# A change to a kernel

A Trainium2 kernel in raw Bass. Each change is traced through the code before it is run; then its result is given, and at the end why.

## The inputs

From the reference program:

~~~python
D_MODEL = 2048
BATCH = 1
SEQ = 128
DEPTH = 2
DEC_BATCH = 1
DEC_SEQ = 128
PAST_LEN = 128
GRID_W = 64
N_MIXERS = 2
NA_HEADS = 16
NA_HEAD_DIM = D_MODEL // NA_HEADS
NA_WIN_ROWS = 8
NA_WIN_COLS = 16
GLA_HEADS = 4
GLA_KEY_DIM = D_MODEL // 2
GLA_VAL_DIM = D_MODEL
GLA_DK = GLA_KEY_DIM // GLA_HEADS
GLA_DV = GLA_VAL_DIM // GLA_HEADS
GLA_GATE_RANK = 16
GLA_GATE_NORM = 16.0
GLA_CHUNK = 64
D_FF = 4 * D_MODEL
ROPE_THETA = 10000.0
EPS = 1e-6
ATTN_Q_BLOCK = 128
N_NA_LAYERS = (DEPTH + 1) // 2
N_GLA_LAYERS = DEPTH // 2
NEG_INF = -1e30
kernel_name = 'hybrid_natten_gla_diffusion_step'
_drawn_inputs = setup_inputs
def setup_inputs(seed: int = 0) -> dict:
    key = jax.random.key(seed)
    ks = jax.random.split(key, 24)
    nrm = lambda k, shape, s: jax.random.normal(k, shape, jnp.float32) * s
    d = D_MODEL
    return {
        'x_prompt': nrm(ks[0], (BATCH, SEQ, d), 1.0),
        'x_sample': nrm(ks[1], (DEC_BATCH, DEC_SEQ, d), 1.0),
        'cache_na_k': nrm(ks[2], (DEC_BATCH, N_NA_LAYERS, NA_HEADS, PAST_LEN, NA_HEAD_DIM), 1.0),
        'cache_na_v': nrm(ks[3], (DEC_BATCH, N_NA_LAYERS, NA_HEADS, PAST_LEN, NA_HEAD_DIM), 1.0),
        'state_gla': nrm(ks[4], (DEC_BATCH, N_GLA_LAYERS, 2, GLA_HEADS, GLA_DK, GLA_DV), 1.0),
        'c': nrm(ks[5], (DEC_BATCH, d), 1.0),
        'c_ctx': nrm(ks[6], (d,), 1.0),
        'w_ada': nrm(ks[7], (DEPTH, d, 6 * d), 0.5 * d ** -0.5),
        'b_ada': nrm(ks[8], (DEPTH, 6 * d), 0.01),
        'norm_g': 1.0 + nrm(ks[9], (DEPTH, 4, d), 0.01),
        'w_qkv_na': nrm(ks[10], (N_NA_LAYERS, d, 3 * d), d ** -0.5),
        'w_o_na': nrm(ks[11], (N_NA_LAYERS, d, d), d ** -0.5),
        'rpb_na': nrm(ks[12], (N_NA_LAYERS, NA_HEADS, 2 * NA_WIN_ROWS - 1, 2 * NA_WIN_COLS - 1), 0.1),
        'w_qkvg_gla': nrm(ks[13], (N_GLA_LAYERS, d, 2 * GLA_KEY_DIM + 2 * GLA_VAL_DIM), d ** -0.5),
        'w_a1_gla': nrm(ks[14], (N_GLA_LAYERS, 2, d, GLA_GATE_RANK), d ** -0.5),
        'w_a2_gla': nrm(ks[15], (N_GLA_LAYERS, 2, GLA_GATE_RANK, GLA_KEY_DIM), GLA_GATE_RANK ** -0.5),
        'b_a_gla': nrm(ks[16], (N_GLA_LAYERS, 2, GLA_KEY_DIM), 0.1),
        'g_head_gla': 1.0 + nrm(ks[17], (N_GLA_LAYERS, GLA_DV), 0.01),
        'w_o_gla': nrm(ks[18], (N_GLA_LAYERS, GLA_VAL_DIM, d), GLA_VAL_DIM ** -0.5),
        'w1_mlp': nrm(ks[19], (DEPTH, d, D_FF), d ** -0.5),
        'w2_mlp': nrm(ks[20], (DEPTH, D_FF, d), D_FF ** -0.5),
    }
def setup_inputs(seed=0):
    import zlib
    import numpy as np
    out = dict(_drawn_inputs(seed))
    spreads = {}
    factors = {'state_gla': 15.741,
     'norm_g': 3.66,
     'rpb_na': 4.019,
     'g_head_gla': 64.0,
     'cache_na_k': 8.0,
     'cache_na_v': 8.0}
    for name, (base, spread) in spreads.items():
        noise = np.random.default_rng([zlib.crc32(name.encode()), seed]).standard_normal(out[name].shape)
        drawn = base * np.exp(spread * noise) if base else spread * noise
        out[name] = __import__('jax').numpy.asarray(drawn.astype(out[name].dtype))
    for name, factor in factors.items():
        out[name] = (out[name] * factor).astype(out[name].dtype)
    return out
~~~

## The kernel

This version passes the check below. Parts that the changes do not touch are left out, as marked.

~~~python
import concourse.bass as bass
from concourse import mybir
from contextlib import ExitStack
import numpy as np
P = 128
D = 2048
KC = D // P
TOK = 128
T2 = 2 * TOK
FF = 4 * D
HID_GROUPS = FF // D
ADA = 6 * D
UNIT_ROWS = 1024
UKC = UNIT_ROWS // P
UC = 256
UNIT = UKC * UC
NA_H = 16
DH = 128
GRID_W = 64
WIN_COLS = 16
LINE = 2 * GRID_W - 1
N_DR = 3
GLA_H = 4
DK = 256
DV = 512
KEY = GLA_H * DK
CHUNK = 64
RANK = 16
EPS = 1e-6
NA_SCALE = DH ** -0.5
# ... lines 31 to 33 left out
ADA_BLOCKS = ADA // P
# ... lines 35 to 47 left out
    after = [same & (s > t), same & (s < t)]
# ... lines 49 to 57 left out
def build_program(nc, x_prompt, x_sample, cache_na_k, cache_na_v, state_gla, c, c_ctx, w_ada, b_ada, norm_g,
# ... lines 59 to 66 left out
    AX = mybir.AxisListType
    ds = bass.ds
    ctx = ExitStack()
    with ctx:
# ... lines 71 to 73 left out
        def sem(name):
            if name not in sems:
                sems[name] = ctx.enter_context(nc.semaphore(name))
            return sems[name]
        with nc.sbuf_tensor("HID", [P, KC, 2 * T2], f32r) as HID:
            pass
        SCR = sb("SCR", [P, 3 * KC * T2])
        with nc.sbuf_tensor("HM", [P, KC, 2 * T2], f32r) as HM:
            pass
        TMP = sb("TMP", [P, 2 * KC * T2])
        X = sb("X", [P, KC, T2])
        RAW = sb("RAW", [P, 2, UNIT])
        with nc.sbuf_tensor("GLA_A", [P, 4, UNIT], f32) as GLA_A:
            pass
        WHI = sb("WHI", [P, 4, UNIT], f32r)
        with nc.sbuf_tensor("GLA_B", [P, 4, UNIT], f32) as GLA_B:
            pass
        WLO = sb("WLO", [P, 4, UNIT], f32r)
        ADW = sb("ADW", [P, 2, UNIT])
        CB = sb("CB", [P, 2048])
        BASE = sb("BASE", [P, P + 2])
        ONES = sb("ONES", [P, P])
        MODT = sb("MODT", [P, 2 * ADA_BLOCKS, 2])
# ... lines 97 to 100 left out
        GAIN = sb("GAIN", [P, KC, 2])
        EPSC = sb("EPSC", [P, 1])
        ONEC = sb("ONEC", [P, 1])
        IDENT = BASE[:, 0:P]
        SEL = BASE[:, P:P + 2]
        S4 = KC * T2
        SQ = SCR[:, 0:S4].rearrange("p (c t) -> p c t", c=KC)
        PART = SCR[:, S4:S4 + 4 * T2].rearrange("p (g t) -> p g t", g=4)
        STD = SCR[:, S4 + 4 * T2:S4 + 5 * T2]
        RSTD = SCR[:, S4 + 5 * T2:S4 + 6 * T2]
# ... lines 111 to 127 stand in the diff
        MLP_SLABS = 2 * HID_GROUPS * D // UC
        M_QKV1 = M_MLP0 + MLP_SLABS
        M_WO1 = M_QKV1 + 3 * D // UC
        M_MLP1 = M_WO1 + D // UC
# ... lines 132 to 139 stand in the diff
        assert A_END == 2 * ADA // UC
        raw_in = [sem("raw_in0"), sem("raw_in1")]
        hi_done = sem("hi_done")
        lo_done = sem("lo_done")
        unit0_used = sem("unit0_used")
# ... lines 145 to 150 stand in the diff
        sel_done = sem("sel_done")
        mod_done = sem("mod_done")
        relu_done = sem("relu_done")
        square_done = sem("square_done")
        hid_hi = sem("hid_hi")
# ... lines 156 to 162 left out
        xn_ready = sem("xn_ready")
        mod_x = sem("mod_x")
        hm_hi = sem("hm_hi")
        y_zero = sem("y_zero")
        MAIN = psum[0:4]
# ... lines 168 to 274 stand in the diff
                tt(HM[:, q, T2:2 * T2], QK[:, q, :], HM[:, q, 0:T2].bitcast(f32), ALU.subtract).then_inc(h_ready, 1)
        def attention_pool(pool):
            pool.wait_ge(bank_free, 4 + 2 * M_WO0)
# ... lines 278 to 295 stand in the diff
        KG = SCR[:, S4 // 2:S4].rearrange("p (s n) -> p s n", s=2)
        QKG = SCR[:, 0:S4].rearrange("p (x s n) -> p x s n", x=2, s=2)
        VG = SCR[:, S4:2 * S4].rearrange("p (s n) -> p s n", s=2)
        GG = SCR[:, 2 * S4:3 * S4].rearrange("p (s n) -> p s n", s=2)
        A1 = SCR[:, 2 * S4:2 * S4 + KC * 64].rearrange("p (c n) -> p c n", c=KC)
        ROT = SCR[:, 2 * S4:3 * S4].rearrange("p (x r h n) -> p x r h n", x=2, r=4, h=2 * GLA_H)
# ... lines 302 to 349 left out
        def gla_tensor(pe):
            mm, turn = nc.tensor.matmul, nc.tensor.transpose
# ... lines 352 to 418 left out
            def head(i, last=False):
                gates_and_turns(i, 1)
                inner(i, 0)
                gate_sums(i, 1)
                outer(i, 0)
                if not last:
                    gates_and_turns(i + 1, 0)
                inner(i, 1)
                if not last:
                    gate_sums(i + 1, 0)
                outer(i, 1)
# ... lines 430 to 471 left out
            def head(i, last=False):
                gates(i, 1)
                decays(i, 1)
                square_o(i, 0)
                if not last:
                    gates(i + 1, 0)
                    decays(i + 1, 0)
                square_o(i, 1)
# ... lines 480 to 606 left out
        def gla_pool(pool):
            tt = nc.gpsimd.tensor_tensor
# ... lines 609 to 647 left out
            for i in range(GLA_H):
                for t in range(2):
# ... lines 650 to 652 left out
                    tt(g, g, EG, ALU.mult).then_inc(sem("gla_sig_used"), 1)
                    pool.wait_ge(sem("gla_sig_used"), n)
                    tt(g, g, GHEAD, ALU.mult).then_inc(sem("gla_gg"), 1)
                    if t == 1:
# ... lines 657 to 661 left out
                        pool.sem_inc(final_free, 1)
# ... lines 663 to 666 left out
            nc.gpsimd.memset(SCR[:, 2 * S4:3 * S4], 0.0).then_inc(y_zero, 1)
        block = ctx.enter_context(nc.Block())
        @block.sync
        def _(sp):
            def load_slab(m, w, row, col):
                for u in range(2):
                    sp.wait_ge(lo_done, m * 2 + u + 1)
                    src = w[ds(row + u * UNIT_ROWS, UNIT_ROWS), ds(col, UC)].rearrange("(c p) n -> p c n", p=P)
                    sp.dma_start(RAW[:, u, :].rearrange("p (c n) -> p c n", c=UKC), src).then_inc(raw_in[u], 16)
            def load_ada(a, layer, col):
                for u in range(2):
                    sp.wait_ge(ada0_used if u == 0 else ada_done, a + 1)
                    src = w_ada[layer, u * UNIT_ROWS:(u + 1) * UNIT_ROWS, ds(col, UC)] \
                        .rearrange("(c p) n -> p c n", p=P)
                    sp.dma_start(ADW[:, u, :].rearrange("p (c n) -> p c n", c=UKC), src).then_inc(ada_in[u], 16)
            def stream(m, bodies, w, row, ada, a=0, layer=0, a_first=0):
                with sp.Fori(0, bodies) as i:
                    for s in range(2):
                        load_slab(i * 2 + (m + s), w, row, i * (2 * UC) + s * UC)
# ... lines 686 to 702 stand in the diff
                        with sp.Fori(0, NB) as i:
                            for s in range(2):
                                mm = g * (4 * NB) + i * 2 + (m + 2 * NB * half + s)
                                if half == 0:
                                    load_slab(mm, w, 0, g * D + i * (2 * UC) + s * UC)
# ... lines 708 to 716 left out
            for q in range(8):
                s, cols = q // 4, slice(512 * (q % 4), 512 * (q % 4) + 512)
                sp.wait_ge(sem("out_staged"), q + 1)
                sp.dma_start((y_prompt, y_sample)[s][0, :, cols], OUTS[:, s, cols]).then_inc(sem("y_out"), 16)
            sp.wait_ge(sem("y_out"), 8 * 16)
        @block.tensor
        def _(pe):
            mm = nc.tensor.matmul
            pe.sem_inc(unit0_used, 2)
            pe.sem_inc(block_done, 4)
            pe.sem_inc(ada0_used, 1)
            pe.sem_inc(ada_done, 1)
            def unit(m, s, u, body):
                pe.wait_ge(lo_done, m * 2 + u + 3)
                slot = 2 * s + u
                hi = WHI[:, slot, :].rearrange("p (c n) -> p c n", c=UKC)
                lo = WLO[:, slot, :].rearrange("p (c n) -> p c n", c=UKC)
                for b in range(2):
# ... lines 735 to 737 left out
                    for k in range(UKC):
                        first, last = u == 0 and k == 0, u == 1 and k == UKC - 1
# ... lines 740 to 744 left out
            def features_out(act):
                def body(bank, hi, lo, b, kc, k, first, last):
                    cols = slice(P * b, P * b + P)
                    mm(bank[:, 0:T2], hi[:, k, cols], act[:, kc, 0:T2], start=first, stop=False)
                    mm(bank[:, 0:T2], hi[:, k, cols], act[:, kc, T2:2 * T2], start=False, stop=False)
                    return mm(bank[:, 0:T2], lo[:, k, cols], act[:, kc, 0:T2], start=False, stop=last)
                return body
            def tokens_out(act):
                def body(bank, hi, lo, b, kc, k, first, last):
                    xh = act[:, kc, TOK * b:TOK * b + TOK]
                    xl = act[:, kc, T2 + TOK * b:T2 + TOK * b + TOK]
                    mm(bank[:, 0:UC], xh, hi[:, k, :], start=first, stop=False)
# ... lines 757 to 766 stand in the diff
                            end = mm(ROWB[32 * j:32 * j + 32, 0:UC], CS[:, UKC * u + k, :], w[:, k, :],
                                     start=(u == 0 and r == 0), stop=(u == 1 and r == 1))
                    end.then_inc(ada0_used if u == 0 else ada_done, 1)
            def ada_select(a):
                pe.wait_ge(row_ready, a + 1)
                pe.wait_ge(mod_done, a + 1)
                for b in range(2):
                    end = mm(SELB[:, 2 * b:2 * b + 2], MROW[:, P * b:P * b + P], SEL, start=True, stop=True)
                end.then_inc(sel_done, 1)
            def step(m, s, body, ada=None, act_waits=None):
                for u in range(2):
                    if act_waits:
                        act_waits(u)
                    unit(m, s, u, body)
                    if ada is not None:
                        (ada_rows if u == 0 else ada_select)(ada)
            def stream(m, bodies, body, ada, a=0, act_waits=None, start=0):
                with pe.Fori(start, bodies) as i:
                    for s in range(2):
                        step(i * 2 + (m + s), s, body, i * ada + (a + s) if s < ada else None, act_waits)
            def filled(f):
                return lambda u: pe.wait_ge(h_ready, 4 * f + 2 + 2 * u)
# ... lines 789 to 801 left out
            for q in range(8):
                s, c0 = q // 4, 4 * (q % 4)
                if q >= 4:
                    pe.wait_ge(sem("x_copied"), q - 3)
                for j in range(4):
                    end = nc.tensor.transpose(MAIN[q % 4][:, P * j:P * j + P],
                                              XLD[:, s, P * (c0 + j):P * (c0 + j + 1)], IDENT)
# ... lines 809 to 824 stand in the diff
                with pe.Fori(0, HID_GROUPS) as g:
                    for half in range(2):
                        with pe.Fori(0, NB) as i:
                            for s in range(2):
                                slab = g * (4 * NB) + i * 2 + (m + 2 * NB * half + s)
                                ada = None
                                if s == 0 and a is not None:
                                    ada = g * (2 * NB) + i + (NB * half + a)
# ... lines 833 to 859 left out
        def _(act):
            actv = nc.scalar.activation
            def split_hi(m, s):
                for u in range(2):
# ... lines 864 to 868 left out
                    actv(WHI[:, 2 * s + u, :], RAW[:, u, :], ACT.Copy).then_inc(hi_done, 1)
            def ada_row(a):
                act.wait_ge(ada_done, a + 2)
                actv(MROW[:, :], ROWB[:, 0:UC], ACT.Copy).then_inc(row_ready, 1)
            def square_hidden(k):
                for b in range(2):
                    act.wait_ge(relu_done, k + b + 1)
                    actv(RELU[:, b, :], RELU[:, b, :], ACT.Square).then_inc(square_done, 1)
            def step(m, s, ada=None, hidden=None, prefetch=True):
                if prefetch:
                    split_hi(m + 1, 1 - s)
                if ada is not None:
                    ada_row(ada)
                if hidden is not None:
                    square_hidden(hidden)
            def stream(m, bodies, ada, a=0):
                with act.Fori(0, bodies) as i:
                    for s in range(2):
                        step(i * 2 + (m + s), s, i * ada + (a + s) if s < ada else None)
            def norm_squares(r, src):
                for g in range(4):
                    if r in (2, 4, 6):
                        act.wait_ge(x_ready, 4 * (r // 2 - 1) + g + 1)
                    actv(SQ[:, 4 * g:4 * g + 4, :], src[:, 4 * g:4 * g + 4, :], ACT.Square).then_inc(squares, 1)
                act.wait_ge(sumsq, r + 1)
                actv(STD, NORMB[:, 0:T2], ACT.Sqrt, bias=EPSC[:, :], scale=1.0 / D).then_inc(std_ready, 1)
            def modulate(f, layer, j):
                shift = ADA_BLOCKS * layer + KC * j
                for g in range(4):
                    act.wait_ge(xn_ready, 4 * f + g + 1)
                    for k in range(4 * g, 4 * g + 4):
                        for s in range(2):
                            t = slice(TOK * s, TOK * s + TOK)
                            end = actv(SQ[:, k, t], SQ[:, k, t], ACT.Identity,
                                       bias=MODT[:, shift + k, s:s + 1], scale=GAIN[:, k, s:s + 1])
                    end.then_inc(mod_x, 1)
                    act.wait_ge(mod_x, 4 * f + g + 1)
                    actv(HM[:, 4 * g:4 * g + 4, 0:T2], SQ[:, 4 * g:4 * g + 4, :], ACT.Copy).then_inc(hm_hi, 1)
            act.dma_start(BASE[:, :], t_base).then_inc(sem("small_in"), 16)
            act.dma_start(SMALL[:, 0, :], norm_g.rearrange("l j (c p) -> (l j c) p", p=P)).then_inc(
# ... lines 909 to 912 left out
            act.dma_start(SMALL[0:KC, 3, :], c_ctx.rearrange("(c p) -> c p", p=P)).then_inc(sem("small_in"), 16)
            act.dma_start(SMALL[KC:2 * KC, 3, :], c[0].rearrange("(c p) -> c p", p=P)).then_inc(
# ... lines 915 to 918 left out
            actv(NGT[:, :], psum[7][:, 0:P], ACT.Copy).then_inc(sem("gains_ready"), 1)
            actv(BT[:, :], psum[7][:, P:P + 2 * ADA_BLOCKS], ACT.Copy).then_inc(sem("biases_ready"), 1)
            actv(CC, psum[7][:, P + 2 * ADA_BLOCKS:P + 2 * ADA_BLOCKS + 2 * KC], ACT.Copy).then_inc(
                sem("cond_copied"), 1)
            act.wait_ge(sem("cond_copied"), 1)
            actv(CE, CC, ACT.Exp, scale=-1.0).then_inc(sem("cond_exp"), 1)
            for q in range(8):
                s, c0 = q // 4, 4 * (q % 4)
                act.wait_ge(sem("x_turned"), q + 1)
# ... lines 928 to 940 stand in the diff
            modulate(1, 0, 3)
            def mlp(layer, m, a, last):
                with act.Fori(0, HID_GROUPS - (1 if last else 0)) as g:
                    mlp_group(g, layer, m, a)
                if last:
                    mlp_group(HID_GROUPS - 1, layer, m, a, last)
# ... lines 947 to 953 left out
            def mlp_body(g, i, half, layer, m, a, end=False):
                for s in range(2):
                    slab = g * (4 * NB) + i * 2 + (m + 2 * NB * half + s)
                    ada = None
                    if s == 0 and a is not None:
                        ada = g * (2 * NB) + i + (NB * half + a)
# ... lines 960 to 978 left out
            for q in range(8):
                act.wait_ge(sem("out_turned"), q + 1)
                actv(OUTS[:, q // 4, 512 * (q % 4):512 * (q % 4) + 512], MAIN[q % 4][:, :], ACT.Copy).then_inc(
                    sem("out_staged"), 1)
        @block.vector
        def _(dve):
            tt = nc.vector.tensor_tensor
            ts = nc.vector.tensor_scalar
            own = sem("dve_own")
            count = [0]
            def link(ins):
                count[0] += 1
                ins.then_inc(own, 1)
                dve.wait_ge(own, count[0])
            dve.sem_inc(lo_done, 2)
            dve.sem_inc(bank_free, 4)
            dve.sem_inc(mod_done, 1)
            dve.sem_inc(hid_done, 2)
# ... lines 997 to 1001 left out
            def ada_mod(a):
                dve.wait_ge(sel_done, a + 1)
                tt(MODT[:, ds(a * 2, 2), :], SELB[:, 0:4].rearrange("p (b s) -> p b s", b=2),
                   BT[:, ds(a * 2, 2)].unsqueeze(2).broadcast_to([P, 2, 2]),
                   ALU.add).then_inc(mod_done, 1)
            def evacuate(m, s, how):
                for b in range(2):
                    dve.wait_ge(block_done, m * 2 + b + 5)
                    how(MAIN[2 * s + b][:, 0:T2], b).then_inc(bank_free, 1)
            def step(m, s, how, ada=None, after=None, prefetch=True):
                if prefetch:
                    split_lo(m + 1, 1 - s)
                evacuate(m, s, how)
                if ada is not None:
                    ada_mod(ada)
                if after:
                    after()
            def stream(m, bodies, how, ada, a=0):
                with dve.Fori(0, bodies) as i:
                    for s in range(2):
                        step(i * 2 + (m + s), s, how(i, s), i * ada + (a + s) if s < ada else None)
            def to_blocks(dst, first):
                return lambda i, s: lambda src, b: ts(
                    dst[:, ds(i * 4 + (first + 2 * s + b), 1), :].rearrange("p o t -> p (o t)"), src, 1.0, None,
                    ALU.mult)
            def to_tokens(dst, col):
                return lambda i, s: lambda src, b: ts(
                    dst[:, b, ds(i * (2 * UC) + (col + s * UC), UC)], src, 1.0, None, ALU.mult)
            def add_to_y(i, s):
# ... lines 1031 to 1034 left out
            def norm_rstd(r):
                for g in range(4):
                    dve.wait_ge(squares, 4 * r + g + 1)
                    nc.vector.tensor_reduce(PART[:, g, :], SQ[:, 4 * g:4 * g + 4, :].rearrange("p c t -> p t c"),
                                            AX.X, ALU.add).then_inc(parts, 1)
                dve.wait_ge(std_ready, r + 1)
                link(nc.vector.reciprocal(RSTD, STD))
            def gain(layer, norm, mod, plus):
                first = ADA_BLOCKS * layer + KC * mod
                ng = NGT[:, (4 * layer + norm) * KC:(4 * layer + norm + 1) * KC]
                link(ts(GAIN[:, :, :], MODT[:, first:first + KC, :], plus, None, ALU.add))
                link(tt(GAIN[:, :, :], GAIN[:, :, :],
                        ng.unsqueeze(2).broadcast_to([P, KC, 2]), ALU.mult))
            def residual(r, layer, norm, mod):
                gain(layer, norm, mod, 0.0)
                norm_rstd(r)
                for g in range(4):
                    q = slice(4 * g, 4 * g + 4)
                    link(tt(SQ[:, q, :], Y[:, q, :], RSTD.unsqueeze(1).broadcast_to([P, 4, T2]), ALU.mult))
                    for k in range(4 * g, 4 * g + 4):
                        for s in range(2):
                            t = slice(TOK * s, TOK * s + TOK)
                            end = nc.vector.scalar_tensor_tensor(X[:, k, t], SQ[:, k, t], GAIN[:, k, s:s + 1],
                                                                 X[:, k, t], ALU.mult, ALU.add)
                    end.then_inc(x_ready, 1)
            def pre_norm(r, f, layer, norm, mod, residual_no=None):
                if residual_no is not None:
                    dve.wait_ge(x_ready, 4 * residual_no + 4)
                gain(layer, norm, mod, 1.0)
# ... lines 1064 to 1070 stand in the diff
                    tt(HM[:, q, T2:2 * T2], SQ[:, q, :], HM[:, q, 0:T2].bitcast(f32), ALU.subtract).then_inc(
                        h_ready, 1)
            split_lo(0, 0)
            dve.wait_ge(sem("cond_exp"), 1)
            link(nc.vector.memset(CS[:, :, :], 0.0))
            link(ts(CE, CE, 1.0, None, ALU.add))
# ... lines 1077 to 1093 stand in the diff
            pre_norm(2, 1 + 0, 0, 2, 4, 0)
            def mlp(layer, m, a, last):
                with dve.Fori(0, HID_GROUPS - (1 if last else 0)) as g:
                    mlp_group(g, layer, m, a)
                if last:
                    mlp_group(HID_GROUPS - 1, layer, m, a, last)
# ... lines 1100 to 1106 left out
            def mlp_body(g, i, half, layer, m, a, end=False):
                for s in range(2):
                    slab = g * (4 * NB) + i * 2 + (m + 2 * NB * half + s)
                    ada = None
                    if s == 0 and a is not None:
                        ada = g * (2 * NB) + i + (NB * half + a)
# ... lines 1113 to 1118 left out
                    for b in range(2):
                        dve.wait_ge(hid_done, k + b + 1)
                        dve.wait_ge(block_done, slab * 2 + b + 5)
                        ts(RELU[:, b, :], MAIN[2 * s + b][:, 0:T2], 0.0, None, ALU.max).then_inc(relu_done, 1)
                    if ada is not None:
                        ada_mod(ada)
                    for b in range(2):
                        dve.wait_ge(square_done, k + b + 1)
                        ts(hid[b][:, 0:T2], RELU[:, b, :], 1.0, None, ALU.mult).then_inc(bank_free, 1)
# ... lines 1128 to 1157 left out
        def _(pool):
# ... lines 1159 to 1175 left out
            for qr in range(2):
                for kr in range(2):
                    src = bass.AP(rpb_pad.tensor, (1 - qr + kr) * NA_H * GRID_W * LINE + mid,
# ... lines 1179 to 1184 left out
                sem("bias_ready"), 1)
# ... lines 1186 to 1215 left out
~~~

## The check

Each version is built for the chip and then run in the instruction-level simulator with its race detector on. The run must end, and the outputs must be finite and agree with the reference within bounds. A version can fail by a data race, a semaphore race, a deadlock, NaN or inf, wrong values, a read of memory that it has not written, or a refusal by the build. The simulator fills memory that was never written with NaN and refuses most reads of bytes that still belong to an earlier tile.

## Change 1, to the kernel above

~~~diff
--- before.py
+++ after.py
@@ -111,17 +111,19 @@
         Y = SCR[:, 2 * S4:3 * S4].rearrange("p (c t) -> p c t", c=KC)
         XLD = SCR[:, 0:S4].rearrange("p (s n) -> p s n", s=2)
         OUTS = XLD
-        SMALL = SCR[:, S4:S4 + 4 * P].rearrange("p (a n) -> p a n", a=4)
-        CE = SCR[:, S4 + 4 * P:S4 + 4 * P + 32]
-        CC = SCR[:, S4 + 5 * P:S4 + 5 * P + 32]
-        WINM = SCR[:, 2 * S4:2 * S4 + P]
-        RPT = SCR[:, 2 * S4 + P:2 * S4 + 2 * P]
+        SMALL = SCR[:, S4 + 8 * T2:S4 + 8 * T2 + 4 * P].rearrange("p (a n) -> p a n", a=4)
+        CE = SCR[:, S4 + 10 * T2:S4 + 10 * T2 + 32]
+        CC = SCR[:, S4 + 11 * T2:S4 + 11 * T2 + 32]
+        WINM = SCR[:, S4 + 6 * T2:S4 + 6 * T2 + P]
+        RPT = SCR[:, S4 + 6 * T2 + P:S4 + 6 * T2 + 2 * P]
         BIAS = CB[:, :].rearrange("p (h k) -> p h k", h=NA_H)
         RELU = CB[:, 0:2 * T2].rearrange("p (b t) -> p b t", b=2)
         QK = SCR[:, 0:2 * S4].rearrange("p (h t) -> p h t", h=2 * NA_H)
         VN = SCR[:, 2 * S4:3 * S4].rearrange("p (s n) -> p s n", s=2)
         psum = [ctx.enter_context(nc.psum_tensor(f"PS{i}", [P, 512], f32)) for i in range(8)]
         rpb_pad = nc.dram_tensor("rpb_pad", [N_DR, NA_H, GRID_W, LINE], f32, kind="Internal").ap()
+        FIRST = [ADW[:, :, :], GLA_A[:, 2:4, :], GLA_B[:, 2:4, :],
+                 SCR[:, 2 * S4:3 * S4].rearrange("p (u n) -> p u n", u=2)]
         M_QKV0 = 0
         M_WO0 = M_QKV0 + 3 * D // UC
         M_MLP0 = M_WO0 + D // UC
@@ -132,8 +134,9 @@
         M_END = M_MLP1 + MLP_SLABS
         NB = D // UC // 2
         A_QKV0 = 2 * D // UC
-        A_WO0 = A_QKV0 + 2 * 3 * NB
-        A_MLP0 = A_WO0 + 2 * NB
+        A_ATT = A_QKV0 + 3 * NB
+        A_WO0 = A_ATT + NA_H
+        A_MLP0 = A_WO0 + NB
         A_QKV1 = A_MLP0 + 2 * HID_GROUPS * NB
         A_WO1 = A_QKV1 + 3 * NB
         A_END = A_WO1 + NB
@@ -145,6 +148,7 @@
         block_done = sem("block_done")
         bank_free = sem("bank_free")
         ada_in = [sem("ada_in0"), sem("ada_in1")]
+        first_in = [sem(f"first_in{p}") for p in range(4)]
         ada0_used = sem("ada0_used")
         ada_done = sem("ada_done")
         row_ready = sem("row_ready")
@@ -168,107 +172,147 @@
         ROWB = psum[4]
         SELB = psum[5]
         NORMB = psum[6]
-        SLOT = 2056
-        def slot(p, at, n):
-            return TMP[:, SLOT * p + at:SLOT * p + at + n]
-        QS = [slot(p, 0, T2) for p in range(2)]
-        KS = [slot(p, 256, T2) for p in range(2)]
-        VS = [slot(p, 512, T2).rearrange("p (s d) -> p s d", s=2) for p in range(2)]
-        KCACHE = [slot(p, 768, DH) for p in range(2)]
-        VCACHE = [slot(p, 896, DH) for p in range(2)]
-        KCT = [slot(p, 1024, P) for p in range(2)]
-        NEWK = TMP[:, 2 * SLOT:2 * SLOT + D]
-        PROB = [slot(p, 1280, 3 * P) for p in range(2)]
-        PROBT = [slot(p, 1664, 3 * P) for p in range(2)]
-        MAXES = [slot(p, 2048, 2) for p in range(2)]
-        NEGMAX = [slot(p, 2050, 2) for p in range(2)]
-        ROWSUM = [slot(p, 2052, 2) for p in range(2)]
-        RECIP = [slot(p, 2054, 2) for p in range(2)]
-        SCORE_B, TURN_B, OUT_B, PROBT_B = psum[0:2], psum[2:4], psum[4:6], psum[6:8]
-        cache_in = [sem("cache_in0"), sem("cache_in1")]
-        head_done = sem("head_done")
+        PAIRS = NA_H // 2
+        W = 2 * DH
+        QS = TMP[:, 0:2 * T2].rearrange("p (h t) -> p h t", h=2)
+        KS = TMP[:, 512:512 + 2 * T2].rearrange("p (h t) -> p h t", h=2)
+        VS = TMP[:, 1024:1024 + 2 * W].rearrange("p (s n) -> p s n", s=2)
+        KCACHE = TMP[:, 1536:1536 + W]
+        VCACHE = TMP[:, 1792:1792 + W]
+        KCT = TMP[:, 2048:2048 + W]
+        PROB = [TMP[:, 2304 + 384 * p:2304 + 384 * p + 3 * P] for p in range(2)]
+        PROBT = [TMP[:, 3072 + 384 * p:3072 + 384 * p + 3 * P] for p in range(2)]
+        MAXES, NEGMAX, ROWSUM, RECIP = (TMP[:, 3840 + 4 * x:3844 + 4 * x] for x in range(4))
+        NEWK = TMP[:, 4096:4096 + D]
+        SCORE_B, TURN_B, OUT_B, PROBT_B = psum[0:2], psum[2], psum[3], psum[6:8]
+        kcache_in, vcache_in = sem("kcache_in"), sem("vcache_in")
+        k_turned = sem("k_turned")
+        pair_done = sem("pair_done")
         o_copied = sem("o_copied")
-        PAIRS = NA_H // 2
-        def attention_tensor(pe):
+        def attention_tensor(pe, ada_rows, ada_select):
             mm, turn = nc.tensor.matmul, nc.tensor.transpose
-            pe.sem_inc(head_done, 2)
+            pe.sem_inc(k_turned, 1)
+            pe.sem_inc(pair_done, 1)
             pe.wait_ge(bank_free, 4 + 2 * M_WO0)
-            with pe.Fori(0, PAIRS) as i:
+            def scores(i, first=False):
+                pe.wait_ge(sem("qk_staged"), i + 1)
+                pe.wait_ge(kcache_in, i * 16 + 16)
+                if not first:
+                    pe.wait_ge(sem("newk_staged"), i)
                 for p in range(2):
-                    pe.wait_ge(sem("qk_staged"), i * 2 + (p + 1))
-                    pe.wait_ge(cache_in[p], i * 32 + 32)
-                    turn(TURN_B[p][:, 0:P], KCACHE[p], IDENT)
-                    turn(TURN_B[p][:, P:2 * P], KS[p][:, 0:TOK], IDENT).then_inc(sem("k_turned"), 1)
-                    for s in range(2):
-                        t = slice(TOK * s, TOK * s + TOK)
-                        mm(SCORE_B[p][:, t], QS[p][:, t], KS[p][:, t], start=True, stop=True)
-                    pe.wait_ge(sem("kct_ready"), i * 2 + (p + 1))
-                    mm(SCORE_B[p][:, 2 * P:3 * P], QS[p][:, TOK:T2], KCT[p], start=True,
+                    turn(TURN_B[:, P * p:P * p + P], KCACHE[:, DH * p:DH * p + DH], IDENT)
+                for p in range(2):
+                    end = turn(TURN_B[:, W + P * p:W + P * p + P], KS[:, p, 0:TOK], IDENT)
+                end.then_inc(k_turned, 1)
+                for p in range(2):
+                    for st in range(2):
+                        t = slice(TOK * st, TOK * st + TOK)
+                        mm(SCORE_B[p][:, t], QS[:, p, t], KS[:, p, t], start=True, stop=True)
+                pe.wait_ge(sem("kct_ready"), i + 1)
+                for p in range(2):
+                    mm(SCORE_B[p][:, 2 * P:3 * P], QS[:, p, TOK:T2], KCT[:, P * p:P * p + P], start=True,
                        stop=True).then_inc(sem("scores_done"), 1)
+            def turn_probs(i):
                 for p in range(2):
                     pe.wait_ge(sem("probs_ready"), i * 2 + (p + 1))
                     for b in range(3):
                         end = turn(PROBT_B[p][:, P * b:P * b + P], PROB[p][:, P * b:P * b + P], IDENT)
                     end.then_inc(sem("probs_turned"), 1)
+            def outputs(i):
+                pe.wait_ge(sem("v_staged"), i + 1)
+                pe.wait_ge(vcache_in, i * 16 + 16)
+                pe.wait_ge(o_copied, i + 1)
                 for p in range(2):
                     pe.wait_ge(sem("probt_ready"), i * 2 + (p + 1))
-                    pe.wait_ge(sem("v_staged"), i * 2 + (p + 1))
-                    pe.wait_ge(o_copied, i * 2 + (p + 1))
-                    mm(OUT_B[p][:, 0:TOK], VS[p][:, 0, :], PROBT[p][:, 0:P], start=True, stop=True)
-                    mm(OUT_B[p][:, TOK:T2], VS[p][:, 1, :], PROBT[p][:, P:2 * P], start=True, stop=False)
-                    mm(OUT_B[p][:, TOK:T2], VCACHE[p], PROBT[p][:, 2 * P:3 * P], start=False,
-                       stop=True).then_inc(head_done, 1)
-        def attention_scalar(act):
+                    o = OUT_B[:, T2 * p:T2 * p + T2]
+                    d = slice(DH * p, DH * p + DH)
+                    mm(o[:, 0:TOK], VS[:, 0, d], PROBT[p][:, 0:P], start=True, stop=True)
+                    mm(o[:, TOK:T2], VS[:, 1, d], PROBT[p][:, P:2 * P], start=True, stop=False)
+                    end = mm(o[:, TOK:T2], VCACHE[:, d], PROBT[p][:, 2 * P:3 * P], start=False, stop=True)
+                end.then_inc(pair_done, 1)
+            def pair(i, last=False):
+                ada = i * 2 + A_ATT
+                ada_rows(ada)
+                turn_probs(i)
+                ada_select(ada)
+                if not last:
+                    scores(i + 1)
+                ada_rows(ada + 1)
+                outputs(i)
+                ada_select(ada + 1)
+            scores(0, True)
+            with pe.Fori(0, PAIRS - 1) as i:
+                pair(i)
+            pair(PAIRS - 1, True)
+        def attention_scalar(act, ada_row):
             actv = nc.scalar.activation
-            with act.Fori(0, PAIRS) as i:
+            def turned_k(i):
+                act.wait_ge(k_turned, i + 2)
+                actv(KCT, TURN_B[:, 0:W], ACT.Copy).then_inc(sem("kct_ready"), 1)
+                actv(NEWK[:, ds(i * W, W)], TURN_B[:, W:2 * W], ACT.Copy).then_inc(sem("newk_staged"), 1)
+            def pair(i, last=False):
+                act.wait_ge(sem("negmax_ready"), i + 1)
                 for p in range(2):
-                    act.wait_ge(sem("k_turned"), i * 2 + (p + 1))
-                    actv(KCT[p], TURN_B[p][:, 0:P], ACT.Copy).then_inc(sem("kct_ready"), 1)
-                    actv(NEWK[:, ds(i * (2 * DH) + p * DH, DH)], TURN_B[p][:, P:2 * P], ACT.Copy).then_inc(
-                        sem("newk_staged"), 1)
-                for p in range(2):
-                    act.wait_ge(sem("negmax_ready"), i * 2 + (p + 1))
-                    actv(PROB[p][:, 0:P], SCORE_B[p][:, 0:P], ACT.Exp, bias=NEGMAX[p][:, 0:1],
-                         accum_out=ROWSUM[p][:, 0:1])
-                    actv(PROB[p][:, P:3 * P], SCORE_B[p][:, P:3 * P], ACT.Exp, bias=NEGMAX[p][:, 1:2],
-                         accum_out=ROWSUM[p][:, 1:2]).then_inc(sem("exp_done"), 1)
+                    actv(PROB[p][:, 0:P], SCORE_B[p][:, 0:P], ACT.Exp, bias=NEGMAX[:, 2 * p:2 * p + 1],
+                         accum_out=ROWSUM[:, 2 * p:2 * p + 1])
+                    end = actv(PROB[p][:, P:3 * P], SCORE_B[p][:, P:3 * P], ACT.Exp,
+                               bias=NEGMAX[:, 2 * p + 1:2 * p + 2], accum_out=ROWSUM[:, 2 * p + 1:2 * p + 2])
+                end.then_inc(sem("exp_done"), 1)
+                ada_row(i * 2 + A_ATT)
                 for p in range(2):
                     act.wait_ge(sem("probs_turned"), i * 2 + (p + 1))
                     actv(PROBT[p], PROBT_B[p][:, 0:3 * P], ACT.Copy).then_inc(sem("probt_ready"), 1)
-            act.wait_ge(o_copied, 2 + NA_H)
+                if not last:
+                    turned_k(i + 1)
+                ada_row(i * 2 + (A_ATT + 1))
+            turned_k(0)
+            with act.Fori(0, PAIRS - 1) as i:
+                pair(i)
+            pair(PAIRS - 1, True)
+            act.wait_ge(o_copied, 1 + PAIRS)
             act.wait_ge(sem("newk_out"), 16)
             for g in range(4):
                 actv(HM[:, 4 * g:4 * g + 4, 0:T2], QK[:, 4 * g:4 * g + 4, :], ACT.Copy).then_inc(sem("o_hi"), 1)
-        def attention_vector(dve, link):
+        def attention_vector(dve, link, ada_mod):
             ts, tt = nc.vector.tensor_scalar, nc.vector.tensor_tensor
-            dve.sem_inc(o_copied, 2)
+            dve.sem_inc(o_copied, 1)
             dve.wait_ge(bank_free, 4 + 2 * M_WO0)
-            def head(ap, h):
-                return ap[:, ds(h, 1), :].rearrange("p o t -> p (o t)")
-            with dve.Fori(0, PAIRS) as i:
-                for p in range(2):
-                    dve.wait_ge(head_done, i * 2 + (p + 1))
-                    ts(QS[p], head(QK, i * 2 + p), NA_SCALE, None, ALU.mult)
-                    ts(KS[p], head(QK, i * 2 + (NA_H + p)), 1.0, None, ALU.mult).then_inc(sem("qk_staged"), 1)
+            def stage(i, first=False):
+                if not first:
+                    dve.wait_ge(sem("scores_done"), i * 2)
+                ts(QS, QK[:, ds(i * 2, 2), :], NA_SCALE, None, ALU.mult)
+                ts(KS, QK[:, ds(i * 2 + NA_H, 2), :], 1.0, None, ALU.mult).then_inc(sem("qk_staged"), 1)
+            def pair(i, last=False):
                 for p in range(2):
                     dve.wait_ge(sem("scores_done"), i * 2 + (p + 1))
                     lat = SCORE_B[p][:, P:2 * P]
-                    tt(lat, lat, head(BIAS, i * 2 + p), ALU.add).then_inc(sem("biased"), 1)
-                    nc.vector.reduce_max(MAXES[p][:, 0:1], SCORE_B[p][:, 0:P], AX.X)
+                    tt(lat, lat, BIAS[:, ds(i * 2 + p, 1), :].rearrange("p o t -> p (o t)"), ALU.add).then_inc(
+                        sem("biased"), 1)
+                    nc.vector.reduce_max(MAXES[:, 2 * p:2 * p + 1], SCORE_B[p][:, 0:P], AX.X)
+                for p in range(2):
                     dve.wait_ge(sem("biased"), i * 2 + (p + 1))
-                    nc.vector.reduce_max(MAXES[p][:, 1:2], SCORE_B[p][:, P:3 * P], AX.X).then_inc(sem("maxed"), 1)
-                    dve.wait_ge(sem("maxed"), i * 2 + (p + 1))
-                    ts(NEGMAX[p], MAXES[p], -1.0, None, ALU.mult).then_inc(sem("negmax_ready"), 1)
+                    end = nc.vector.reduce_max(MAXES[:, 2 * p + 1:2 * p + 2], SCORE_B[p][:, P:3 * P], AX.X)
+                end.then_inc(sem("maxed"), 1)
+                dve.wait_ge(sem("maxed"), i + 1)
+                ts(NEGMAX, MAXES, -1.0, None, ALU.mult).then_inc(sem("negmax_ready"), 1)
+                if not last:
+                    stage(i + 1)
+                dve.wait_ge(sem("exp_done"), i + 1)
+                nc.vector.reciprocal(RECIP, ROWSUM).then_inc(sem("recip_done"), 1)
+                dve.wait_ge(sem("recip_done"), i + 1)
                 for p in range(2):
-                    dve.wait_ge(sem("exp_done"), i * 2 + (p + 1))
-                    nc.vector.reciprocal(RECIP[p], ROWSUM[p]).then_inc(sem("recip_done"), 1)
-                    dve.wait_ge(sem("recip_done"), i * 2 + (p + 1))
-                    ts(PROB[p][:, 0:P], PROB[p][:, 0:P], RECIP[p][:, 0:1], None, ALU.mult)
-                    ts(PROB[p][:, P:3 * P], PROB[p][:, P:3 * P], RECIP[p][:, 1:2], None,
+                    ts(PROB[p][:, 0:P], PROB[p][:, 0:P], RECIP[:, 2 * p:2 * p + 1], None, ALU.mult)
+                    ts(PROB[p][:, P:3 * P], PROB[p][:, P:3 * P], RECIP[:, 2 * p + 1:2 * p + 2], None,
                        ALU.mult).then_inc(sem("probs_ready"), 1)
-                for p in range(2):
-                    dve.wait_ge(head_done, i * 2 + (p + 3))
-                    ts(head(QK, i * 2 + p), OUT_B[p][:, 0:T2], 1.0, None, ALU.mult).then_inc(o_copied, 1)
+                ada_mod(i * 2 + A_ATT)
+                dve.wait_ge(pair_done, i + 2)
+                ts(QK[:, ds(i * 2, 2), :], OUT_B[:, :].rearrange("p (h t) -> p h t", h=2), 1.0, None,
+                   ALU.mult).then_inc(o_copied, 1)
+                ada_mod(i * 2 + (A_ATT + 1))
+            stage(0, True)
+            with dve.Fori(0, PAIRS - 1) as i:
+                pair(i)
+            pair(PAIRS - 1, True)
             for g in range(4):
                 q = slice(4 * g, 4 * g + 4)
                 dve.wait_ge(sem("o_hi"), g + 1)
@@ -278,18 +322,19 @@
             pool.dma_start(new_na_v[0, 0].rearrange("h t d -> t h d"),
                            VN[:, 0, :].rearrange("p (h d) -> p h d", h=NA_H)).then_inc(sem("newv_out"), 16)
             with pool.Fori(0, PAIRS) as i:
-                for p in range(2):
-                    pool.wait_ge(head_done, i * 2 + (p + 1))
-                    pool.wait_ge(sem("bias_ready"), 1)
-                    for dst, src in ((KCACHE[p], cache_na_k), (VCACHE[p], cache_na_v)):
-                        pool.dma_start(dst, src[0, 0, ds(i * 2 + p, 1)].rearrange("o t d -> (o t) d")) \
-                            .then_inc(cache_in[p], 16)
-                    nc.gpsimd.tensor_copy(VS[p], VN[:, :, ds(i * (2 * DH) + p * DH, DH)]).then_inc(
-                        sem("v_staged"), 1)
-            pool.wait_ge(sem("newk_staged"), NA_H)
+                pool.wait_ge(k_turned, i + 1)
+                pool.wait_ge(sem("bias_ready"), 1)
+                pool.dma_start(KCACHE.rearrange("p (h d) -> p h d", h=2),
+                               cache_na_k[0, 0, ds(i * 2, 2)].rearrange("h t d -> t h d")).then_inc(kcache_in, 16)
+                pool.wait_ge(sem("bias_ready"), 1)
+                pool.wait_ge(pair_done, i + 1)
+                pool.dma_start(VCACHE.rearrange("p (h d) -> p h d", h=2),
+                               cache_na_v[0, 0, ds(i * 2, 2)].rearrange("h t d -> t h d")).then_inc(vcache_in, 16)
+                nc.gpsimd.tensor_copy(VS, VN[:, :, ds(i * W, W)]).then_inc(sem("v_staged"), 1)
+            pool.wait_ge(sem("newk_staged"), PAIRS)
             pool.dma_start(new_na_k[0, 0].rearrange("h t d -> t h d"),
                            NEWK.rearrange("p (h d) -> p h d", h=NA_H)).then_inc(sem("newk_out"), 16)
-            pool.wait_ge(head_done, 2 + NA_H)
+            pool.wait_ge(pair_done, 1 + PAIRS)
             pool.wait_ge(sem("newv_out"), 16)
             nc.gpsimd.memset(SCR[:, 2 * S4:3 * S4], 0.0).then_inc(y_zero, 1)
         QG = SCR[:, 0:S4 // 2].rearrange("p (s n) -> p s n", s=2)
@@ -686,17 +731,29 @@
                         if s < ada:
                             load_ada(i * ada + (a + s), layer, i * (ada * UC) + (a + s - a_first) * UC)
             wq0 = w_qkv_na[0]
+            def load_first(i, p):
+                for u in range(2):
+                    src = w_ada[0, u * UNIT_ROWS:(u + 1) * UNIT_ROWS, ds(i * (4 * UC) + p * UC, UC)] \
+                        .rearrange("(c p) n -> p c n", p=P)
+                    sp.dma_start(FIRST[p][:, u, :].rearrange("p (c n) -> p c n", c=UKC), src).then_inc(
+                        first_in[p], 16)
+            for p in range(4):
+                load_first(0, p)
             load_slab(0, wq0, 0, 0)
-            with sp.Fori(0, A_QKV0) as i:
-                load_ada(i, 0, i * UC)
+            with sp.Fori(1, A_QKV0 // 4) as i:
+                for p in range(4):
+                    sp.wait_ge(ada_done, i * 4 + (p - 2))
+                    load_first(i, p)
             load_slab(1, wq0, 0, UC)
             load_ada(A_QKV0, 0, A_QKV0 * UC)
-            load_ada(A_QKV0 + 1, 0, (A_QKV0 + 1) * UC)
             with sp.Fori(1, 3 * NB) as i:
                 for s in range(2):
                     load_slab(i * 2 + s, wq0, 0, i * (2 * UC) + s * UC)
-                    load_ada(i * 2 + (A_QKV0 + s), 0, i * (2 * UC) + (A_QKV0 + s) * UC)
-            stream(M_WO0, NB, w_o_na[0], 0, 2, A_WO0, 0, 0)
+                    if s == 0:
+                        load_ada(i + A_QKV0, 0, i * UC + A_QKV0 * UC)
+            with sp.Fori(0, NA_H) as i:
+                load_ada(i + A_ATT, 0, i * UC + A_ATT * UC)
+            stream(M_WO0, NB, w_o_na[0], 0, 1, A_WO0, 0, 0)
             def mlp(layer, m, a):
                 with sp.Fori(0, HID_GROUPS) as g:
                     for half, w in ((0, w1_mlp[layer]), (1, w2_mlp[layer])):
@@ -757,10 +814,15 @@
                     mm(bank[:, 0:UC], xh, lo[:, k, :], start=False, stop=False)
                     return mm(bank[:, 0:UC], xl, hi[:, k, :], start=False, stop=last)
                 return body
-            def ada_rows(a):
+            def ada_rows(a, first=None):
                 for u in range(2):
-                    pe.wait_ge(ada_in[u], a * 16 + 16)
-                    w = ADW[:, u, :].rearrange("p (c n) -> p c n", c=UKC)
+                    if first is None:
+                        pe.wait_ge(ada_in[u], a * 16 + (16 - A_QKV0 * 16))
+                        w = ADW[:, u, :].rearrange("p (c n) -> p c n", c=UKC)
+                    else:
+                        i, p = first
+                        pe.wait_ge(first_in[p], i * 32 + 32)
+                        w = FIRST[p][:, u, :].rearrange("p (c n) -> p c n", c=UKC)
                     for r in range(2):
                         for j in range(4):
                             k = 4 * r + j
@@ -809,16 +871,15 @@
                 end.then_inc(sem("x_turned"), 1)
             pe.wait_ge(sem("ones_set"), 3)
             pe.wait_ge(sem("cond_ready"), 1)
-            with pe.Fori(0, A_QKV0) as i:
-                ada_rows(i)
-                ada_select(i)
             norm_sum(0)
-            with pe.Fori(0, 2 * NB) as i:
-                for s in range(2):
-                    step(i * 2 + s, s, features_out(HM), i * 2 + (A_QKV0 + s), filled(0))
-            stream(M_QKV0 + 4 * NB, NB, tokens_out(HM), 2, A_QKV0 + 4 * NB)
-            attention_tensor(pe)
-            stream(M_WO0, NB, features_out(HM), 2, A_WO0, filled(1))
+            with pe.Fori(0, A_QKV0 // 4) as i:
+                for p in range(4):
+                    ada_rows(i * 4 + p, (i, p))
+                    ada_select(i * 4 + p)
+            stream(M_QKV0, 2 * NB, features_out(HM), 1, A_QKV0, filled(0))
+            stream(M_QKV0 + 4 * NB, NB, tokens_out(HM), 1, A_QKV0 + 2 * NB)
+            attention_tensor(pe, ada_rows, ada_select)
+            stream(M_WO0, NB, features_out(HM), 1, A_WO0, filled(1))
             norm_sum(1)
             norm_sum(2)
             def mlp(layer, m, a, f):
@@ -928,13 +989,13 @@
                 actv(X[:, c0:c0 + 4, TOK * s:TOK * s + TOK],
                      MAIN[q % 4][:, :].rearrange("p (c t) -> p c t", c=4), ACT.Copy).then_inc(sem("x_copied"), 1)
             act.wait_ge(sem("x_copied"), 8)
+            norm_squares(0, X)
             with act.Fori(0, A_QKV0) as i:
                 ada_row(i)
-            norm_squares(0, X)
             modulate(0, 0, 0)
-            stream(M_QKV0, 3 * NB, 2, A_QKV0)
-            attention_scalar(act)
-            stream(M_WO0, NB, 2, A_WO0)
+            stream(M_QKV0, 3 * NB, 1, A_QKV0)
+            attention_scalar(act, ada_row)
+            stream(M_WO0, NB, 1, A_WO0)
             act.wait_ge(bank_free, 4 + 2 * M_MLP0)
             norm_squares(1, Y)
             norm_squares(2, X)
@@ -1064,7 +1125,10 @@
                 norm_rstd(r)
                 for g in range(4):
                     q = slice(4 * g, 4 * g + 4)
-                    tt(SQ[:, q, :], X[:, q, :], RSTD.unsqueeze(1).broadcast_to([P, 4, T2]), ALU.mult).then_inc(xn_ready, 1)
+                    tt(SQ[:, q, :], X[:, q, :], RSTD.unsqueeze(1).broadcast_to([P, 4, T2]), ALU.mult).then_inc(
+                        xn_ready, 1)
+                modulated_lo(f)
+            def modulated_lo(f):
                 for g in range(4):
                     q = slice(4 * g, 4 * g + 4)
                     dve.wait_ge(hm_hi, 4 * f + g + 1)
@@ -1077,17 +1141,21 @@
             link(nc.vector.reciprocal(CE, CE))
             tt(CS[:, :, 0:2], CC.rearrange("p (s c) -> p c s", s=2), CE.rearrange("p (s c) -> p c s", s=2),
                ALU.mult).then_inc(sem("cond_ready"), 1)
+            norm_rstd(0)
+            link(tt(SQ, X[:, :, :], RSTD.unsqueeze(1).broadcast_to([P, KC, T2]), ALU.mult))
             dve.wait_ge(sem("biases_ready"), 1)
             with dve.Fori(0, A_QKV0) as i:
                 ada_mod(i)
             dve.wait_ge(mod_done, A_QKV0 + 1)
-            pre_norm(0, 0, 0, 0, 1)
+            gain(0, 0, 1, 1.0)
+            dve.sem_inc(xn_ready, 4)
+            modulated_lo(0)
             dve.wait_ge(sem("bias_ready"), 1)
-            stream(M_QKV0, 2 * NB, to_blocks(QK, 0), 2, A_QKV0)
-            stream(M_QKV0 + 4 * NB, NB, to_tokens(VN, 0), 2, A_QKV0 + 4 * NB)
-            attention_vector(dve, link)
+            stream(M_QKV0, 2 * NB, to_blocks(QK, 0), 1, A_QKV0)
+            stream(M_QKV0 + 4 * NB, NB, to_tokens(VN, 0), 1, A_QKV0 + 2 * NB)
+            attention_vector(dve, link, ada_mod)
             dve.wait_ge(y_zero, 1)
-            stream(M_WO0, NB, add_to_y, 2, A_WO0)
+            stream(M_WO0, NB, add_to_y, 1, A_WO0)
             dve.wait_ge(bank_free, 4 + 2 * M_MLP0)
             dve.wait_ge(mod_done, A_MLP0 + 1)
             residual(1, 0, 1, 2)
~~~

### Trace

1. The hunks, in order.
   - SCR views: SMALL, CE, CC, WINM and RPT move inside SCR 5632 to 6944. FIRST names four two-unit buffers: ADW, GLA_A[2:4], GLA_B[2:4] and SCR 8192:12288.
   - Ada indices: A_ATT is new, and A_WO0 and A_MLP0 are recomputed.
   - Semaphores: `first_in[0..3]` are new.
   - Attention: buffers become one set per pair in TMP. Banks are scores 0 and 1, turns 2, outputs 3, probs 6 and 7. `head_done` and `cache_in` give way to `pair_done`, `k_turned`, `kcache_in` and `vcache_in`. Ada steps are interleaved on PE, ACT and DVE.
   - Pool: cache loads and the VS copy become per pair.
   - SP: `load_first`, one ada per QKV body, 16 ada loads for attention, then the WO0 stream.
   - PE `ada_rows`: a `first` form, and an `ada_in` offset.
   - PE, ACT and DVE prologues: norm 0 moves before the first ada loop, and stream rates drop from 2 to 1.

2. Constants. UC is 256, so NB = 2048/256/2 = 4, A_QKV0 = 16, M_WO0 = 24. A_ATT = 16+12 = 28, A_WO0 = 44, A_MLP0 = 48, A_QKV1 = 80, A_WO1 = 92, A_END = 96. `assert A_END == 2 * ADA // UC` needs 2*12288/256 = 96, so it holds.

3. SCR views. PART is 4096:5120, STD 5120:5376, RSTD 5376:5632, WINM 5632:5760, RPT 5760:5888, SMALL 6144:6656, CE 6656:6688, CC 6912:6944. None overlap. QK later covers WINM and RPT, but `dve.wait_ge(sem("bias_ready"), 1)` stands before the DVE stream that writes QK. The Pool lines that use WINM are left out.

4. FIRST loads. GLA_A and GLA_B are released before WHI and WLO are allocated, so FIRST[1] and FIRST[2] presumably lie on slots 2 and 3 of those. Can slab 1's split overwrite weights still being read? `split_hi(1, 1)` is issued after ACT's loop of `ada_row`, whose last wait is `ada_done` >= 17. That value means rows 15 are finished. DVE reaches `split_lo(1, 1)` only after `mod_done` >= 17, later still.

5. FIRST reuse. SP trip i=1, p=0 waits `ada_done` >= 2, which is the initial 1 plus rows 0. At i=3, p=3 it waits 13 = 1 + rows 0..11, and the buffer's last reader was a=11. Both are exact. `first_in[p]` is awaited at 32, 64, 96 and 128, the full sum of both DMAs, and the next pair is issued only after those rows are done. A partial count from a DMA's engines therefore cannot satisfy a wait early. Then `load_ada(16)` gives `ada_in` 16, and PE waits 16*16+16-256 = 16.

6. Prologue order. PE `norm_sum(0)` needs ACT's squares and DVE's parts. DVE sends `cond_ready` before `norm_rstd(0)`, and ACT's squares come before its ada loop, so there is no cycle. `dve.sem_inc(xn_ready, 4)` is a sequencer increment, and the Trainium skill's PSUM page warns that such an increment is no completion signal. Here the SQ write carries `link`, which waits for its completion, and `gain` links too. This closes.

7. Attention protocol within its own section.
   - scores(0) raises `k_turned` to 2 and `turned_k(0)` waits 2. scores(1) waits `newk_staged` 1 before rewriting TURN_B.
   - `stage(1)` waits `scores_done` 2, so QS and KS are free.
   - scores(1) overwrites banks 0 and 1 only after `turn_probs(0)`, which needs `probs_ready`, which follows `exp_done` 1. ACT's reads are finished.
   - outputs(0) waits `o_copied` 1 and outputs(7) waits 8. `pair_done` runs from 1 to 9 and the final waits ask for 9.
   - ROWB and SELB are banks 4 and 5, clear of bank 3.
   - Pool trip i loads VCACHE at `pair_done` >= i+1, the count after outputs(i-1). It loads KCACHE at `k_turned` >= i+1.
   No fault arises inside this section if every engine can enter it.

8. Can every engine enter it? ACT, DVE and PE must finish slab 23 first. ACT's QKV stream is `stream(M_QKV0, 3 * NB, 1, A_QKV0)`, with 12 bodies and slabs 0..23. `step` runs `if prefetch: split_hi(m + 1, 1 - s)` and the stream does not turn prefetch off. At i=11, s=1 it therefore calls `split_hi(24, 0)`, which reads RAW holding slab 24, the first of WO0. The wait lines in `split_hi` are left out, but `load_slab` increments `raw_in[u]`, and ACT is the engine that copies RAW into WHI.

9. When does SP load slab 24? The QKV loop issues `load_slab(i * 2 + s, ...)` for i up to 11, ending at slab 23. Formerly `stream(M_WO0, ...)` followed at once, and its first act was `load_slab(24)`. Now 16 ada loads stand between:
   `with sp.Fori(0, NA_H) as i: load_ada(i + A_ATT, 0, ...)`.
   The trip i=0 loads a=28. It waits `ada0_used` >= 29 and `ada_done` >= 29, which rows 27 give during slab 22 (s == 0), so it passes. The trip i=1 loads a=29 and waits `ada0_used` >= 30, which needs PE's `ada_rows(28)`.

10. Where is `ada_rows(28)`? In PE's stream only s = 0 has ada, i*1+24 for the V part, so 27 is the last one there. Ada 28 is the first line of attention `pair(0)`, after `scores(0, True)` and after `pe.wait_ge(bank_free, 4 + 2 * M_WO0)`, which is 52.

11. What gives `bank_free` 52? DVE's evacuation of slab 23. DVE's `step(23, ...)` runs `split_lo(24, 0)` before `evacuate`. The lo part needs ACT's hi part of slab 24, and so slab 24 in RAW. Before slab 23 is evacuated the count is 4 + 2*23 = 50, so PE halts at 50 against 52.

12. The cycle in full. SP waits `ada0_used` >= 30, with the value at 29. PE waits `bank_free` >= 52, with the value at 50. DVE waits inside `split_lo(24)` on ACT's split. ACT waits inside `split_hi(24)` for slab 24, which SP has not issued. Could another queue load slab 24? `load_slab` is local to the SP block and the next call for m = 24 is in the WO0 stream. Could the SP waits be non-blocking? `sp.wait_ge` holds the issuing sequencer; the Trainium skill's DMA page says a semaphore wait for a DMA happens there before dispatch. The DMA cannot slip ahead.

13. Does hiding the `split_hi` wait leave an escape? Without a wait for slab 24's arrival, ACT would split whatever RAW held on every slab, which the passing version could not survive. DVE's and ACT's counts are also sequential, so none can skip slab 24.

14. Weighing. The attention handshakes close on printed lines. The cycle in steps 8 to 12 does not depend on timing and is reached at the end of the QKV stream, before attention starts. The unseen Pool and split lines offer only a small chance of a different first failure. The forecast is that the four engines stop waiting on one another.

Verdict before the run: it deadlocks (chance of passing: 4 in 100).

### Result

The version deadlocked.

~~~text
DeadlockException: Deadlock detected!
simulate(): machine quiescent with 6 timeline(s) still parked — deadlock:
  Core 0: DVE waits for ACT, ACT waits for SP, SP waits for PE, PE waits for DVE.
  The program has branches, so an instruction said to be still to come may never run.
  Core 0: DVE is stuck at I-5117 (TensorTensor, kernel.py:1061): hi_done (Sem102) is 48 and must be >= 49. ACT I-3927 (Activation, kernel.py:930) adds 1 on each pass of its loop, and ACT is stuck in that loop at I-3945; 41 more instructions would add to it.
  Core 0: ACT is stuck at I-3945 (RegisterAlu, just before kernel.py:930): raw_in0 (Sem100) is 384 and must be >= 400. SP I-235 (DMACopy, kernel.py:720) would add 16, but comes 10 instructions after I-7445, where SP is stuck; 13 more instructions would add to it.
  Core 0: SP is stuck at I-7445 (FusedRegOps, just before kernel.py:726): ada0_used (Sem113) is 29 and must be >= 30. PE I-1467 (Matmult, kernel.py:829) would add 1, but comes 21 instructions after I-1434, where PE is stuck; 8 more instructions would add to it.
  Core 0: PE is stuck at I-1434 (EventSemaphore, just before kernel.py:203): bank_free (Sem106) is 50 and must be >= 52. DVE I-5081 (TensorScalarPtr, kernel.py:1089) adds 1 on each pass of its loop, and DVE is stuck in that loop at I-5117; 55 more instructions would add to it.
  Core 0: PL is stuck at I-7262 (DMACopy, kernel.py:322): bank_free (Sem106) is 50 and must be >= 52. DVE I-5081 (TensorScalarPtr, kernel.py:1089) adds 1 on each pass of its loop, and DVE is stuck in that loop at I-5117; 55 more instructions would add to it.
~~~

## Trying a fix

Steps 8 to 12 found this: ACT's `raw_in0` at 384 against 400 is slab 24, SP's `ada0_used` is 29 against 30, and PE's `bank_free` is 50 against 52. The repair issues slab 24 before the 16 attention ada loads and peels it from the WO0 stream.

~~~diff
--- before.py
+++ after.py
@@ -752,7 +752,14 @@
                     if s == 0:
                         load_ada(i + A_QKV0, 0, i * UC + A_QKV0 * UC)
+            load_slab(M_WO0, w_o_na[0], 0, 0)
             with sp.Fori(0, NA_H) as i:
                 load_ada(i + A_ATT, 0, i * UC + A_ATT * UC)
-            stream(M_WO0, NB, w_o_na[0], 0, 1, A_WO0, 0, 0)
+            load_ada(A_WO0, 0, A_WO0 * UC)
+            load_slab(M_WO0 + 1, w_o_na[0], 0, UC)
+            with sp.Fori(1, NB) as i:
+                for s in range(2):
+                    load_slab(i * 2 + (M_WO0 + s), w_o_na[0], 0, i * (2 * UC) + s * UC)
+                    if s == 0:
+                        load_ada(i + A_WO0, 0, i * UC + A_WO0 * UC)
             def mlp(layer, m, a):
                 with sp.Fori(0, HID_GROUPS) as g:
~~~

Slab 24 waits for `lo_done` 49 and 50, which slab 23's split supplies before attention, so `split_hi(24, 0)` proceeds and `bank_free` reaches 52. Slab 25 is first split in WO0's first step, after ada 43 is consumed. Each of slabs 24 to 31 and ada 44 to 47 is still loaded once, in order. The main risk is a race or wrong value in the attention section, which the deadlock kept from running; its printed handshakes close, so passing is likely. Chance of passing: 82 in 100.

The patched version passed the check.

The run confirms that slab 24 ahead of the 16 ada loads cures the deadlock, and that the attention section, which had not run before, completes and agrees with the reference. The patched version was not run on a chip. It adds no wait and keeps the whole change. Slab 25 still stands behind the attention ada loads. The count that lets slab 24 be issued, `lo_done` at 50 after slab 23's split, rests on the left-out lines of `split_lo`; the passing run agrees with it.

## Why change 1 failed

The deciding rule comes from the code and the message: on an in-order queue, a blocked wait holds back every later load. Before the change, no ada load stood between slab 23 and slab 24 beyond those whose waits the QKV bodies satisfied, so the prefetch of slab 24 always found its data. The Trainium skill's page on debugging hangs lists unsatisfiable semaphore waits as a cause of hangs, so a chip would hang too (not run).

The trace in hindsight. The forecast was right. Steps 8 to 12 decided it, and they hold. Step 8 rested on the left-out wait in `split_hi`, and step 11 on the left-out `split_lo`; the message supplies both, `raw_in0` for ACT and `hi_done` for DVE. Step 4 placed FIRST[1] and FIRST[2] by a presumption. The patched version keeps those buffers and the attention handshakes and meets no failure there in the simulator, which settles nothing about the chip.

To carry over. When loads paced by a later phase are put on an in-order queue, check that every load the other engines prefetch before entering that phase is issued ahead of the first wait that only that phase can satisfy.
